# Rework of who splits and stores the feed-forward operands for the last down-projection block, with new step positions for operand splits, tail weight loads and gate-phase loads

A Trainium2 kernel in Tile, reviewed for correctness before it was run.

## The reference

~~~python
import math
import jax, jax.numpy as jnp
from jax import lax
import numpy as np
D_MODEL = 1024
BATCH = 1
SEQ = 1024
DEPTH = 1
N_META = 16
BLOCK = 128
META_PAD = BLOCK - N_META
RET_HEADS = 4
RET_DK = D_MODEL // 8
RET_DV = D_MODEL // 4
DIFF_HEADS = 8
DIFF_HD = D_MODEL // 16
DIFF_VD = 2 * DIFF_HD
CONV_WIDTH = D_MODEL
CONV_K = 3
N_BRANCH = 3
BRANCH_W = D_MODEL
D_FF = 4 * D_MODEL
EPS = 1e-6
NEG_INF = -1e30
IN_WIDTHS = (RET_HEADS * RET_DK, RET_HEADS * RET_DK, RET_HEADS * RET_DV, RET_HEADS * RET_DV,
             2 * DIFF_HEADS * DIFF_HD, 2 * DIFF_HEADS * DIFF_HD, DIFF_HEADS * DIFF_VD,
             CONV_WIDTH, CONV_WIDTH, CONV_WIDTH, N_BRANCH * D_MODEL)
D_IN = sum(IN_WIDTHS)
kernel_name = "hybrid_retention_diffattn_shortconv_block"
def rms_norm(x, w):
    xf = x.astype(jnp.float32)
    y = xf * lax.rsqrt(jnp.mean(xf * xf, axis=-1, keepdims=True) + EPS)
    return (y * w.astype(jnp.float32)).astype(x.dtype)
def head_layer_norm(y):
    yf = y.astype(jnp.float32)
    mu = jnp.mean(yf, axis=-1, keepdims=True)
    var = jnp.mean(jnp.square(yf - mu), axis=-1, keepdims=True)
    return ((yf - mu) * lax.rsqrt(var + EPS)).astype(y.dtype)
def pad_front(t, n):
    return jnp.pad(t, [(0, 0), (n, 0)] + [(0, 0)] * (t.ndim - 2))
def column_bounds():
    bounds, start = [], 0
    for w in IN_WIDTHS:
        bounds.append((start, start + w))
        start += w
    return bounds
def retention(q, k, v):
    b = q.shape[0]
    dt = q.dtype
    k = k * (RET_DK ** -0.5)
    q, k, v = (pad_front(t, META_PAD) for t in (q, k, v))
    nc = q.shape[1] // BLOCK
    def chunks(t):
        return t.reshape(b, nc, BLOCK, RET_HEADS, t.shape[-1]).transpose(1, 0, 3, 2, 4)
    log_g = jnp.log1p(-jnp.exp2(-5.0 - jnp.arange(RET_HEADS, dtype=jnp.float32)))
    i = jnp.arange(BLOCK, dtype=jnp.float32)
    dist = i[:, None] - i[None, :]
    intra = jnp.where(dist >= 0, jnp.exp(log_g[:, None, None] * jnp.maximum(dist, 0.0)), 0.0).astype(dt)
    q_decay = jnp.exp(log_g[:, None] * (i + 1.0)).astype(dt)
    k_decay = jnp.exp(log_g[:, None] * (BLOCK - 1.0 - i)).astype(dt)
    s_decay = jnp.exp(log_g * BLOCK).astype(dt)
    def step(state, qkv):
        qc, kc, vc = qkv
        scores = jnp.einsum('bhid,bhjd->bhij', qc, kc) * intra
        out = (jnp.einsum('bhij,bhjv->bhiv', scores, vc)
               + jnp.einsum('bhid,bhdv->bhiv', qc * q_decay[:, :, None], state))
        state = state * s_decay[:, None, None] + jnp.einsum('bhjd,bhjv->bhdv', kc * k_decay[:, :, None], vc)
        return state, out
    s0 = jnp.zeros((b, RET_HEADS, RET_DK, RET_DV), dt)
    _, out = lax.scan(step, s0, (chunks(q), chunks(k), chunks(v)))
    out = out.transpose(1, 0, 3, 2, 4).reshape(b, nc * BLOCK, RET_HEADS, RET_DV)
    return out[:, META_PAD:]
def diff_attention(q, k, v, lam, subln_w, lam_init):
    b = q.shape[0]
    q, k, v = (pad_front(t, META_PAD) for t in (q, k, v))
    p = q.shape[1]
    nb = p // BLOCK
    kt = k.transpose(0, 2, 3, 1, 4)
    vt = v.transpose(0, 2, 1, 3)
    qb = q.reshape(b, nb, BLOCK, DIFF_HEADS, 2, DIFF_HD).transpose(1, 0, 3, 4, 2, 5)
    slopes = jnp.exp2(-8.0 / DIFF_HEADS * (jnp.arange(DIFF_HEADS, dtype=jnp.float32) + 1.0))
    kpos = jnp.arange(p)
    scale = DIFF_HD ** -0.5
    def block(args):
        qblk, bi = args
        qpos = bi * BLOCK + jnp.arange(BLOCK)
        dist = (qpos[:, None] - kpos[None, :]).astype(jnp.float32)
        valid = (dist >= 0) & (kpos[None, :] >= META_PAD)
        logits = (jnp.einsum('bhmqd,bhmkd->bhmqk', qblk, kt, preferred_element_type=jnp.float32) * scale
                  - slopes[:, None, None, None] * dist)
        probs = jax.nn.softmax(jnp.where(valid, logits, NEG_INF), axis=-1)
        attn = probs[:, :, 0] - lam * probs[:, :, 1]
        return jnp.einsum('bhqk,bhkv->bhqv', attn.astype(vt.dtype), vt)
    out = lax.map(block, (qb, jnp.arange(nb)))
    out = out.transpose(1, 0, 3, 2, 4).reshape(b, p, DIFF_HEADS, DIFF_VD)[:, META_PAD:]
    return rms_norm(out, subln_w) * (1.0 - lam_init)
def short_conv(u, w):
    return lax.conv_general_dilated(
        u, w[:, None, :].astype(u.dtype), window_strides=(1,), padding=[(CONV_K - 1, 0)],
        dimension_numbers=('NWC', 'WIO', 'NWC'), feature_group_count=u.shape[-1])
def hybrid_layer(x, layer, norm1_w, w_in, conv_w, lam_vecs, subln_w, w_branch, w_out, norm2_w, w_up, w_down):
    b, l, _ = x.shape
    h = rms_norm(x, norm1_w)
    (rq, rk, rv, rg, dq, dk, dv, cb, cc, cx, gates) = [h @ w_in[:, s:e] for s, e in column_bounds()]
    ret = retention(rq.reshape(b, l, RET_HEADS, RET_DK), rk.reshape(b, l, RET_HEADS, RET_DK),
                    rv.reshape(b, l, RET_HEADS, RET_DV))
    ret = head_layer_norm(ret).reshape(b, l, BRANCH_W) * jax.nn.silu(rg)
    lam_init = 0.8 - 0.6 * math.exp(-0.3 * layer)
    lv = lam_vecs.astype(jnp.float32)
    lam = jnp.exp(jnp.sum(lv[0] * lv[1])) - jnp.exp(jnp.sum(lv[2] * lv[3])) + lam_init
    diff = diff_attention(dq.reshape(b, l, DIFF_HEADS, 2, DIFF_HD), dk.reshape(b, l, DIFF_HEADS, 2, DIFF_HD),
                          dv.reshape(b, l, DIFF_HEADS, DIFF_VD), lam, subln_w, lam_init).reshape(b, l, BRANCH_W)
    conv = cb * short_conv(cc * cx, conv_w)
    g = jax.nn.sigmoid(gates.astype(jnp.float32)).astype(x.dtype).reshape(b, l, N_BRANCH, D_MODEL)
    merged = (g[:, :, 0] * (ret @ w_branch[0]) + g[:, :, 1] * (diff @ w_branch[1])
              + g[:, :, 2] * (conv @ w_branch[2]))
    x = x + merged @ w_out
    u = jnp.square(jax.nn.relu(rms_norm(x, norm2_w) @ w_up))
    return x + u @ w_down
def setup_inputs(seed: int = 0) -> dict:
    key = jax.random.key(seed)
    ks = jax.random.split(key, 13)
    nrm = jax.random.normal
    f32 = jnp.float32
    return {
        "x": nrm(ks[0], (BATCH, SEQ, D_MODEL), f32),
        "meta_tokens": nrm(ks[1], (N_META, D_MODEL), f32),
        "norm1_w": 1.0 + 0.02 * nrm(ks[2], (DEPTH, D_MODEL), f32),
        "w_in": nrm(ks[3], (DEPTH, D_MODEL, D_IN), f32) * D_MODEL ** -0.5,
        "conv_w": nrm(ks[4], (DEPTH, CONV_K, CONV_WIDTH), f32) * CONV_K ** -0.5,
        "diff_lambda": 0.1 * nrm(ks[5], (DEPTH, 4, DIFF_HD), f32),
        "diff_subln_w": 1.0 + 0.02 * nrm(ks[6], (DEPTH, DIFF_VD), f32),
        "w_branch": nrm(ks[7], (DEPTH, N_BRANCH, BRANCH_W, D_MODEL), f32) * BRANCH_W ** -0.5,
        "w_out": nrm(ks[8], (DEPTH, D_MODEL, D_MODEL), f32) * D_MODEL ** -0.5,
        "norm2_w": 1.0 + 0.02 * nrm(ks[9], (DEPTH, D_MODEL), f32),
        "w_up": nrm(ks[10], (DEPTH, D_MODEL, D_FF), f32) * D_MODEL ** -0.5,
        "w_down": nrm(ks[11], (DEPTH, D_FF, D_MODEL), f32) * D_FF ** -0.5,
        "final_norm_w": 1.0 + 0.02 * nrm(ks[12], (D_MODEL,), f32),
    }
def reference(x, meta_tokens, norm1_w, w_in, conv_w, diff_lambda, diff_subln_w, w_branch, w_out,
              norm2_w, w_up, w_down, final_norm_w):
    b = x.shape[0]
    meta = jnp.broadcast_to(meta_tokens.astype(x.dtype)[None], (b, N_META, D_MODEL))
    h = jnp.concatenate([meta, x], axis=1)
    for layer in range(DEPTH):
        h = hybrid_layer(h, layer, norm1_w[layer], w_in[layer], conv_w[layer], diff_lambda[layer],
                         diff_subln_w[layer], w_branch[layer], w_out[layer], norm2_w[layer],
                         w_up[layer], w_down[layer])
    return rms_norm(h[:, N_META:], final_norm_w)
_drawn_inputs = setup_inputs
def setup_inputs(seed=0):
    import zlib
    import numpy as np
    out = dict(_drawn_inputs(seed))
    spreads = {}
    factors = {'diff_subln_w': 7.148, 'norm2_w': 3.545, 'final_norm_w': 2.875}
    for name, (base, spread) in spreads.items():
        noise = np.random.default_rng([zlib.crc32(name.encode()), seed]).standard_normal(out[name].shape)
        drawn = base * np.exp(spread * noise) if base else spread * noise
        out[name] = __import__('jax').numpy.asarray(drawn.astype(out[name].dtype))
    for name, factor in factors.items():
        out[name] = (out[name] * factor).astype(out[name].dtype)
    return out
~~~

## The kernel before

This version passed the check below.

Parts that the change does not touch are left out, as marked.

~~~python
import math
from contextlib import ExitStack, nullcontext
import numpy as np
import concourse.bacc as bacc
import concourse.bass as bass
import concourse.tile as tile
from concourse import mybir
from concourse._compat import with_exitstack
from concourse.bass_utils import run_bass_kernel_spmd
F32 = mybir.dt.float32
F32R = mybir.dt.float32r
I32 = mybir.dt.int32
AF = mybir.ActivationFunctionType
ALU = mybir.AluOpType
P = 128
D = 1024
SEQ = 1024
META = 16
T = SEQ + META
KT = D // P
FF = 4 * D
EPS = 1e-6
NEG = -1e30
LAM_INIT = 0.8 - 0.6 * math.exp(-0.3 * 0)
RH = 4
DH = 8
G_RQ, G_RK, G_RV, G_RG = 0, 4, 8, 16
G_DQ, G_DK, G_DV = 24, 32, 40
G_CB, G_CC, G_CX, G_GATE = 48, 56, 64, 72
CH_ALL = ((0, 348), (348, 346), (694, 346))
CH_TOK = ((META, 512), (META + 512, 512))
CH_CONV = ((META - 2, 342), (META + 340, 342), (META + 682, 342))
V_N1, V_N2, V_FN, V_CONV, V_SUB = 0, 8, 16, 24, 48
R_GK, R_KD, R_KM, R_S, R_S2 = 0, 4, 8, 12, 16
C_Z, C_ID, C_MASK, C_RT = 0, T, T + P, T + 2 * P
C_W = T + 2 * P + 20
SLOTS = {"H": 16, "A": 6, "Q": 4, "B": 4, "S": 2, "C": 8, "t2": 7, "R": 1}
PSB = {"mm": 3, "s": 2, "t": 2, "o": 1}
TCK = dict(schedule_with_timeline_sim=True)
TURNS = ("mm", "s", "t", "mm", "s", "t", "mm")
LOE = (0, 1)
SQP = (2,)
SQL = 0
VL = 2
HP = 0
LAG = 1
POOLF = ((1, 2, 3, 5, 6, 7), (1, 3, 5, 7), (1, 5))
TAIL = ((0, 512), (512, 256), (768, 256))
ATT_WAITS = (0, 0, 1, 1, 1, 2, 2, 2, 1, 1, 2, 2)
RET_WAITS = (2, 1, 2, 1, 2, 1, 2, 1, 2)
# ... lines 51 to 61 left out
def trunk_kernel(ctx: ExitStack, tc, x, w_in, w_branch, w_out, w_up, w_down, w_down2, w_down3, vecs, lam_in, consts, y):
    nc = tc.nc
    PSUM = bass.MemoryType.PSUM
    mixers, gates = ExitStack(), ExitStack()
    cp = ctx.enter_context(tc.tile_pool(name="cp", bufs=1, side="left"))
    sm = mixers.enter_context(tc.tile_pool(name="sm", bufs=6, side="left"))
    ap = mixers.enter_context(tc.tile_pool(name="ap", bufs=1, side="left"))
    sp = mixers.enter_context(tc.tile_pool(name="sp", bufs=1, side="left"))
    xp = gates.enter_context(tc.tile_pool(name="xp", bufs=1, side="right"))
    wp = gates.enter_context(tc.tile_pool(name="wp", bufs=3, side="right"))
    ps = gates.enter_context(tc.tile_pool(name="ps", bufs=1, space=PSUM))
    dp = ctx.enter_context(tc.tile_pool(name="dp", bufs=1, space=bass.MemoryType.DRAM))
    uid = [0]
    def slot(tag, shape, dt=F32):
        uid[0] += 1
        return (xp if tag in ("H", "R", "t2") else sp).tile(shape, dt, tag=tag, bufs=SLOTS[tag], name=f"{tag}{uid[0]}")
    def bank(tag):
        uid[0] += 1
        return ps.tile([P, 512], F32, tag=tag, bufs=PSB[tag], name=f"p{tag}{uid[0]}")
    def small(shape, tag, dt=F32, bufs=4):
        uid[0] += 1
        return sm.tile(shape, dt, tag=tag, bufs=bufs, name=f"{tag}{uid[0]}")
    def dram(shape):
        uid[0] += 1
        return dp.tile(shape, F32, tag=f"d{uid[0]}", name=f"d{uid[0]}")
# ... lines 87 to 90 left out
    cst = ap.tile([P, C_W], F32, name="cst")
    vec = cp.tile([P, 49], F32, name="vec")
    onesr = cp.tile([P, P], F32R, name="onesr")
    epst = cp.tile([P, 1], F32, name="epst")
    wsub = cp.tile([P, 1], F32, name="wsub")
    nlam = cp.tile([P, 1], F32, name="nlam")
    ma = [ap.tile([96, 256], F32R, name=f"ma{i}") for i in range(1)]
    vm = [ap.tile([96, P], F32R, name=f"vm{i}") for i in range(2)]
    ident = cst[:, C_ID:C_ID + P]
    mask = cst[:, C_MASK:C_MASK + P]
    zb = cst[:, C_Z:C_Z + T]
    def rt(col, h, n=P):
        return cst[0:n, C_RT + col + h:C_RT + col + h + 1]
    with tc.high_priority():
        a.preload_act_table_set("natural_log_exp_and_others")
    v.memset(epst, EPS)
    ones = f32(onesr)
    v.memset(ones, 1.0)
    for t in ma + vm:
        v.memset(f32(t), 0.0)
    def split(src, hi, lo, eng=None):
        a.copy(out=hi, in_=src)
        (eng or v).tensor_tensor(out=lo, in0=src, in1=f32(hi), op=ALU.subtract)
    HW = D // 2
    def weights(src, tag=None, lo_eng=nc.gpsimd):
        out = []
        with tc.high_priority():
            for z in range(2):
                uid[0] += 1
                raw = wp.tile([P, HW], F32, tag="raw", name=f"raw{uid[0]}")
                nc.sync.dma_start(out=raw, in_=src[:, z * HW:(z + 1) * HW])
                if tag is None:
                    hi = wp.tile([P, HW], F32R, tag="whi", name=f"whi{uid[0]}")
                    lo = wp.tile([P, HW], F32R, tag="wlo", name=f"wlo{uid[0]}")
                else:
                    both = slot(tag, [P, 2, HW], F32R)
                    hi, lo = both[:, 0], both[:, 1]
                split(raw, hi, lo, lo_eng)
                out.append((hi, lo))
        return out
    def kstep(pt, wt, xs, i, c0, w, start, stop):
        hi, lo = wt[i // 4]
        s = slice((i % 4) * P, (i % 4 + 1) * P)
        xh, xl = xs[i]
        nc.tensor.matmul(pt, lhsT=hi[:, s], rhs=xh[:, c0:c0 + w], start=start, stop=False)
        nc.tensor.matmul(pt, lhsT=hi[:, s], rhs=xl[:, c0:c0 + w], start=False, stop=False)
        nc.tensor.matmul(pt, lhsT=lo[:, s], rhs=xh[:, c0:c0 + w], start=False, stop=stop)
    turns = ["mm"]
    spin = [0]
    def next_bank():
        spin[0] += 1
        return bank(turns[spin[0] % len(turns)])
    def gemm(wt, xs, c0, w):
        pt = next_bank()[:, 0:w]
        n = len(xs)
        for i in range(n):
            kstep(pt, wt, xs, i, c0, w, i == 0, i == n - 1)
        return pt
    def gemm2(wt, xs):
        pts = [next_bank() for _ in range(2)]
        n = len(xs)
        for i in range(n):
            for j in range(2):
# ... lines 154 to 166 left out
    def load_x(ks):
        with tc.high_priority():
            for k in ks:
                nc.sync.dma_start(out=xr[k], in_=x[:, k, :])
    H = [(slot("H", [P, T], F32R), slot("H", [P, T], F32R)) for _ in range(KT)]
    R = slot("R", [P, T])
    def first_groups(g0, g1):
        load_x(range(0, 1))
        with tc.high_priority():
            nc.sync.dma_start(out=vec, in_=vecs)
        wts = [weights(w_in[g0], lo_eng=nc.vector if LOE[0] else nc.gpsimd)]
        load_x(range(1, 3))
# ... lines 179 to 181 left out
        def step(j, i):
            for (c0, w), pt in zip(CH_ALL, pts[j]):
                kstep(pt[:, 0:w], wts[j], H, i, c0, w, i == 0, i == KT - 1)
        def squares(k):
# ... lines 186 to 195 left out
        for k in range(KT - SQL, KT):
            squares(k)
        for (c0, w), tag in zip(CH_ALL, ("o", "t", "o")):
            c = slice(c0, c0 + w)
            ssq = bank(tag)[:, 0:w]
            v.tensor_tensor(out=xr[0][:, c], in0=xr[0][:, c], in1=xr[KT - 1][:, c], op=ALU.add)
            nc.tensor.matmul(ssq, lhsT=ones, rhs=xr[0][:, c], start=True, stop=True)
            with tc.high_priority() if HP > 1 else nullcontext():
                rstd_from(ssq, D, R[:, c], slot("t2", [P, w]))
        for k in range(KT - VL, KT):
            step(1, k)
        return [[pt[:, 0:w] for (c0, w), pt in zip(CH_ALL, pp)] for pp in pts]
    def scaled(out, pt, c0, w):
        v.tensor_tensor(out=out, in0=pt, in1=R[:, c0:c0 + w], op=ALU.mult)
    def lambdas():
        lamt = slot("t2", [P, 320])
        nc.sync.dma_start(out=lamt[:, 0:256], in_=lam_in)
        lp = lamt[:, 256:320]
        ls = small([P, 4], "ls", bufs=1)
# ... lines 215 to 218 left out
        v.tensor_tensor(out=nlam, in0=ls[:, 3:4], in1=ls[:, 2:3], op=ALU.subtract)
        v.tensor_scalar(out=nlam, in0=nlam, scalar1=-LAM_INIT, scalar2=None, op0=ALU.add)
        v.tensor_scalar(out=wsub, in0=vec[:, V_SUB:V_SUB + 1], scalar1=1.0 - LAM_INIT, scalar2=None, op0=ALU.mult)
    dT, cT, rT = (dram([P, KT, SEQ]) for _ in range(3))
    def meta_stack(dst, src, first, scale=None):
        n = src.shape[-1]
        hi_rows = (0, 64) if first else (0, 32)
# ... lines 226 to 292 left out
    def diff_attn(h, ops):
# ... lines 294 to 297 left out
        def logits(b, m, st):
# ... lines 299 to 323 left out
            return pt
        def combine(p0, p1, st):
            rs = small([P, 2], "rs")
            v.reciprocal(out=rs, in_=st)
# ... lines 328 to 478 left out
    def ret_core(h, ops, yt):
# ... lines 480 to 524 left out
        for c in range(8):
# ... lines 526 to 542 left out
            if c % 2 == 1:
# ... lines 544 to 557 left out
                for _ in range(4):
                    v.tensor_tensor(out=tt, in0=rr, in1=rr, op=ALU.mult)
                    v.scalar_tensor_tensor(out=tt, in0=tt, scalar=-0.5, in1=av, op0=ALU.mult, op1=ALU.mult)
                    v.scalar_tensor_tensor(out=rr, in0=tt, scalar=1.5, in1=rr, op0=ALU.add, op1=ALU.mult)
                v.tensor_scalar(out=rr, in0=rr, scalar1=rt(R_S, h), scalar2=None, op0=ALU.mult)
                for j in range(2):
                    v.tensor_scalar(out=ysb[:, j], in0=ysb[:, j], scalar1=mv[:, j, 0:1], scalar2=rr[:, j],
                                    op0=ALU.subtract, op1=ALU.mult)
                pend.append((c - 1, ysb))
            yield RET_WAITS[1 + c]
            if c % 2 == 0 and pend:
                turn(*pend.pop(0))
        turn(*pend.pop(0))
    def chain(*gens):
        for g in gens:
            yield from g
    def weave(core, fill):
        for n in core:
            for _ in range(n):
                next(fill, None)
        for _ in fill:
            pass
# ... lines 580 to 583 left out
    for h in range(DH):
        ops = box.pop(0)
        nxt = diff_dense(h + 1, box) if h + 1 < DH else ret_dense(0, box)
        weave(diff_attn(h, ops), chain(nxt, conv(h)))
    prev = None
    for h in range(RH):
        for t in late:
            t()
        late.clear()
        ops = box.pop(0)
        yt = []
        fill = []
        if prev is not None:
            fill.append(ret_gate(h - 1, prev))
        if h + 1 < RH:
# ... lines 599 to 605 left out
    pa = ctx.enter_context(tc.tile_pool(name="pa", side="left", **reuse))
    mp = ctx.enter_context(tc.tile_pool(name="mp", side="left", **reuse))
    RING = {"raw": 10, "w": 5, "t": 6, "g": 3, "k": 2, "X": 16}
    def half(i):
        return slice(i * 512, (i + 1) * 512)
    def temp(tag, shape, dt=F32):
        uid[0] += 1
        return (mp if tag in ("raw", "w") else mq).tile(shape, dt, tag=tag, bufs=RING[tag], name=f"{tag}{uid[0]}")
    def opnd(first, shape):
        uid[0] += 1
        pool, n = (pa, 8) if first else (pb, 6)
        return pool.tile(shape, F32R, tag="op", bufs=n, name=f"op{uid[0]}")
    ORDER = ("B11", "B21", "T1", "B22", "T2", "T3", "T4")
    PLAIN = {"B11": (0, 0), "B21": (1, 0), "B22": (1, 1)}
    BR = ((2, cT), (1, dT), (0, rT))
    GD = {br: dram([P, KT, SEQ]) for br, _ in BR}
    READY = ORDER[:5]
    TD = {br: {n: dram([P, 2, 4, 512] if n in READY else [P, 4, 512]) for n in ORDER} for br, _ in BR}
    def ready(br, k, n, src):
        w = temp("w", [P, 2, 512], F32R)
        split(src, w[:, 0], w[:, 1])
        nc.gpsimd.dma_start(out=TD[br][n][:, :, k], in_=f32(w))
    def branch_sums(br, k):
        src = dict(BR)[br]
        b = {}
        for z in range(2):
            for j in range(2):
                b[z, j] = temp("raw", [P, 512])
                nc.sync.dma_start(out=b[z, j], in_=src[:, 4 * z + k, half(j)])
        for n, zj in PLAIN.items():
            ready(br, k, n, b[zj])
        t1 = temp("raw", [P, 512])
        v.tensor_tensor(out=t1, in0=b[0, 1], in1=b[0, 0], op=ALU.subtract)
        t3, t2, t4 = b[1, 1], b[0, 0], b[1, 0]
        v.tensor_tensor(out=t3, in0=t3, in1=b[0, 1], op=ALU.subtract)
        v.tensor_tensor(out=t2, in0=t2, in1=t3, op=ALU.add)
        v.tensor_tensor(out=t4, in0=t4, in1=t2, op=ALU.subtract)
        for n, t in (("T3", t3), ("T4", t4)):
            nc.gpsimd.dma_start(out=TD[br][n][:, k], in_=t)
        ready(br, k, "T1", t1)
        ready(br, k, "T2", t2)
    turns[:] = TURNS
    last_sig = None
    SET = {}
    sums_todo = [(br, k) for br, _ in BR for k in range(4)]
    for n, (br, f) in enumerate((br, f) for br, _ in BR for f in range(KT)):
        wt = weights(w_in[G_GATE + br * KT + f], lo_eng=v)
        for c0, w in CH_TOK:
            pt = gemm(wt, H, c0, w)
            gt = slot("t2", [P, 512])
            scaled(gt, pt, c0, w)
            last_sig = a.activation(out=gt, in_=gt, func=AF.Sigmoid)
            nc.gpsimd.dma_start(out=GD[br][:, f, c0 - META:c0 - META + w], in_=gt)
        if n % 2 == 1:
            branch_sums(*sums_todo.pop(0))
        if 10 <= n < 18 and n % 2 == 0:
            name = ORDER[(n - 10) // 2]
            SET[name] = [opnd(True, [P, 4, 512]) for _ in range(2)]
            for z in range(2):
                nc.sync.dma_start(out=f32(SET[name][z]), in_=TD[2][name][:, z])
    gates.close()
    pb = ctx.enter_context(tc.tile_pool(name="pb", side="right", **reuse))
    mq = ctx.enter_context(tc.tile_pool(name="mq", side="right", **reuse))
    p8 = ctx.enter_context(tc.tile_pool(name="p8", space=PSUM, **reuse))
    def acc_bank():
        uid[0] += 1
        return p8.tile([P, 512], F32, tag="b", bufs=8, name=f"pb{uid[0]}")
    LP, LL = 2, 3
    steps = []
    work = {}
    fetch = {}
    soon = {}
    def at(table, s, fn):
        table.setdefault(s, []).append(fn)
    class Quad:
        def __init__(self, srcs, nk, B, use, pre=False):
            self.srcs, self.nk, self.B, self.use, self.pre = srcs, nk, B, use, pre
            self.A = [[None, None] for _ in range(7)]
            self.raw = {}
            self.kept = {}
        def fill(self, i):
            for p in range(2):
                t = temp("raw", [P, 512])[:, 0:self.nk * P]
                nc.sync.dma_start(out=t, in_=self.srcs[p][i])
                self.raw[p, i] = t
        def load(self, i):
            if i < 2:
# ... lines 693 to 696 left out
        def op(self, i, p, src):
            w = temp("w", [P, 2, 512], F32R)[:, :, 0:self.nk * P]
            split(src, w[:, 0], w[:, 1])
            self.A[i][p] = (w[:, 0], w[:, 1])
        def prep(self, i, half):
            r = self.raw
            comb = lambda d, x0, x1, o: v.tensor_tensor(out=d, in0=x0, in1=x1, op=o)
            for p in range(2) if half == 0 else ():
                if i == 2:
                    s1 = r[p, 4] = temp("raw", [P, 512])[:, 0:self.nk * P]
                    comb(s1, r[p, 2], r[p, 3], ALU.add)
                elif i == 3:
                    comb(r[p, 4], r[p, 4], r[p, 0], ALU.subtract)
                    comb(r[p, 1], r[p, 1], r[p, 4], ALU.subtract)
                elif i == 5:
                    comb(r[p, 0], r[p, 0], r[p, 2], ALU.subtract)
            self.op(i, half, r[half, (0, 1, 4, 1, 4, 0, 3)[i]])
        def pe(self, i, p):
            if i == 0:
# ... lines 716 to 719 left out
            more = i >= 3
            w, b, nk = self.A[i][p], self.B[ORDER[i]], self.nk
            for k in range(nk):
                s = slice(k * P, (k + 1) * P)
                first = k == 0 and not more
                nc.tensor.matmul(pt, lhsT=w[0][:, s], rhs=b[0][:, k], start=first, stop=False, skip_group_check=True)
                nc.tensor.matmul(pt, lhsT=w[0][:, s], rhs=b[1][:, k], start=False, stop=False, skip_group_check=True)
                nc.tensor.matmul(pt, lhsT=w[1][:, s], rhs=b[0][:, k], start=False, stop=k == nk - 1, skip_group_check=True)
        def keep(self, pt):
            t = temp("t", [P, 512])
            a.copy(out=t, in_=pt)
            return t
        def copy(self, i, p):
            K = self.kept
# ... lines 734 to 741 left out
        def evac(self, i, p):
            K = self.kept
# ... lines 744 to 753 left out
            elif i == 6:
                self.use(p, 1, 0, K["ch", p])
    def open_op(B, name, nk, left):
        if nk == 4:
            B[name] = (opnd(left, [P, 4, 512]), opnd(left, [P, 4, 512]))
        else:
            both = opnd(left, [P, 2, 2, 512])
            B[name] = (both[:, 0], both[:, 1])
    G = nc.gpsimd
    def turn_over(L, B, nk, source, in_parts, left_names):
        def load(name, z):
            if z == 0:
                open_op(B, name, nk, name in left_names)
            G.dma_start(out=f32(B[name][z]), in_=source(name)[:, z])
        whole = []
        for i, name in enumerate(ORDER):
            if name in in_parts:
                for z in range(2):
                    at(fetch, L + i + 1 + z, lambda name=name, z=z: load(name, z))
            else:
                at(fetch, L + i + 1, lambda name=name: whole_load(name))
                whole += [(name, k) for k in range(nk)]
        def whole_load(name):
            open_op(B, name, nk, name in left_names)
            G.dma_start(out=f32(B[name][1]), in_=source(name))
        def split_op(name, k):
            oh, ol = B[name]
            split(f32(ol[:, k]), oh[:, k], ol[:, k])
        n0 = 7 - len(whole) // nk
        for n, (name, k) in enumerate(whole):
            at(work, L + n0 + 3 + n // 3 * (1 if nk == 4 else 2), lambda name=name, k=k: split_op(name, k))
    def product_step(q, i):
        steps.append((lambda: q.load(i), lambda p: q.prep(i, p), lambda p: q.pe(i, p), lambda p: q.evac(i, p), lambda p: q.copy(i, p)))
    def pairs_of(w, quad):
        return [[w[2 * p + r][:, half(z)] for r in range(2) for z in range(2)] for p in (2 * quad, 2 * quad + 1)]
    M = {}
    FIRST = ORDER[:4]
    SETS = {2: SET, 1: {}, 0: {}}
    for n, (br, _) in enumerate(BR):
        for quad in range(2):
            L = len(steps)
            gt = {}
            def gate_load(r, j, br=br, quad=quad, gt=gt):
                for p in range(2):
                    gt[p, r, j] = temp("g", [P, 512])
                    nc.sync.dma_start(out=gt[p, r, j], in_=GD[br][:, 4 * quad + 2 * p + r, half(j)])
            def use(p, r, j, src, br=br, quad=quad, gt=gt):
                f = 4 * quad + 2 * p + r
                g = gt[p, r, j]
                if br == 2:
                    M[f, j] = temp("X", [P, 512])
                    v.tensor_tensor(out=M[f, j], in0=src, in1=g, op=ALU.mult)
                else:
                    v.tensor_tensor(out=g, in0=src, in1=g, op=ALU.mult)
                    v.tensor_tensor(out=M[f, j], in0=M[f, j], in1=g, op=ALU.add)
            for s, (r, j) in ((-1, (0, 0)), (2, (0, 1)), (4, (1, 1)), (5, (1, 0))):
                at(fetch, L + s, lambda r=r, j=j, fn=gate_load: fn(r, j))
            q = Quad(pairs_of(w_branch[br * KT:(br + 1) * KT], quad), 4, SETS[br], use)
            for i in range(7):
                product_step(q, i)
        if n < 2:
            nxt = BR[n + 1][0]
            turn_over(L, SETS[nxt], 4, lambda name, nxt=nxt: TD[nxt][name], READY, FIRST)
    def last_load(name):
        open_op(SET, name, 4, False)
        if name in READY:
            for z in range(2):
                G.dma_start(out=f32(SET[name][z]), in_=TD[2][name][:, z])
        else:
            G.dma_start(out=f32(SET[name][1]), in_=TD[2][name])
    def last_split(name):
        oh, ol = SET[name]
        for k in range(4):
            split(f32(ol[:, k]), oh[:, k], ol[:, k])
    for i, name in enumerate(ORDER[4:]):
        at(fetch, i, lambda name=name: last_load(name))
        if name not in READY:
            at(work, 2 + i, lambda name=name: last_split(name))
    MO = {}
    KO = (0, 1, 2, 3, 4, 6, 5, 7)
    def merged(f, js):
        if f not in MO:
            MO[f] = opnd(True, [P, 2, SEQ])
        for j in js:
            split(M[f, j], MO[f][:, 0, half(j)], MO[f][:, 1, half(j)])
    for s, todo in ((3, ((0, (0, 1)), (1, (0, 1)))), (4, ((2, (0, 1)), (3, (0, 1)))), (5, ((4, (0,)), (6, (0,)))),
                    (8, ((4, (1,)), (6, (1,)))), (9, ((5, (1,)), (7, (1,))))):
        for f, js in todo:
            at(work, L + s, lambda f=f, js=js: merged(f, js))
    at(soon, L + 7, lambda: [merged(f, (0,)) for f in (5, 7)])
    S0 = len(steps)
    X2 = {}
    xd = dram([P, KT, SEQ])
    xin, sq, acc, R2 = {}, {}, {}, {}
    class Out:
# ... lines 849 to 851 left out
        def load(self):
            self.raw = [temp("raw", [P, 512]) for _ in range(2)]
            for z in range(2):
                nc.sync.dma_start(out=self.raw[z], in_=w_out[self.f][:, half(z)])
        def load_x(self):
            self.x = temp("g", [P, 512])
            nc.sync.dma_start(out=self.x, in_=x[:, self.f, META + self.j * 512:META + self.j * 512 + 512])
        def prep(self, z):
            w = temp("w", [P, 2, 512], F32R)
            split(self.raw[z], w[:, 0], w[:, 1])
            self.w.append(w)
        def pe(self, p):
            if p == 0:
                self.pt = acc_bank()
            for n in range(4 * p, 4 * p + 4):
                k = KO[n]
                wt, s = self.w[k // 4], slice(k % 4 * P, k % 4 * P + P)
                mh, ml = MO[k][:, 0, half(self.j)], MO[k][:, 1, half(self.j)]
                nc.tensor.matmul(self.pt, lhsT=wt[:, 0, s], rhs=mh, start=n == 0, stop=False)
                nc.tensor.matmul(self.pt, lhsT=wt[:, 0, s], rhs=ml, start=False, stop=False)
                nc.tensor.matmul(self.pt, lhsT=wt[:, 1, s], rhs=mh, start=False, stop=n == 7)
        def evac(self, p):
            if p == 0:
                return
            f, j = self.f, self.j
            xc = X2[f, j] = temp("X", [P, 512])
            v.tensor_tensor(out=xc, in0=self.pt, in1=self.x, op=ALU.add)
            if f == 0:
                acc[j] = temp("k", [P, 512])
                a.activation(out=acc[j], in_=xc, func=AF.Square)
            else:
                sq[j] = temp("t", [P, 512])
                a.activation(out=sq[j], in_=xc, func=AF.Square)
                if f < KT - 1:
                    v.tensor_tensor(out=acc[j], in0=acc[j], in1=sq[j], op=ALU.add)
        def store(self):
            G.dma_start(out=xd[:, self.f, half(self.j)], in_=X2[self.f, self.j])
    for j in range(2):
        for f in range(KT):
            o = Out(j, f)
            s = len(steps)
            at(fetch, s - 2, o.load_x)
            at(fetch, s + 1, o.store)
            steps.append((o.load, o.prep, o.pe, o.evac, lambda p: None))
    def token_scale(j):
        ssq = acc_bank()
        nc.tensor.matmul(ssq, lhsT=ones, rhs=acc[j], start=True, stop=False)
        nc.tensor.matmul(ssq, lhsT=ones, rhs=sq[j], start=False, stop=True)
        R2[j] = rstd_from(ssq, D, temp("k", [P, 512]), temp("t", [P, 512]))
    US = {}
    U_LEFT = ORDER[3:]
# ... lines 903 to 908 left out
    def up_ops(name, src, ks):
        if name not in US:
            open_op(US, name, 4, name in U_LEFT)
        for k in ks:
            split(blk(*src, k), US[name][0][:, k], US[name][1][:, k])
    def up_plain(name, ks):
        for k in ks:
            normalise(*PLAIN[name], k)
        up_ops(name, PLAIN[name], ks)
    def differ(dst, x0, x1, ks=range(4)):
        for k in ks:
            v.tensor_tensor(out=blk(*dst, k), in0=blk(*x0, k), in1=blk(*x1, k), op=ALU.subtract)
    def up_t1(ks):
        for k in ks:
            normalise(0, 1, k)
        differ((0, 1), (0, 1), (0, 0), ks)
        up_ops("T1", (0, 1), ks)
    E0 = len(steps)
    mid = {S0 + 9: lambda: token_scale(0), E0: lambda: token_scale(1)}
    for n, name in enumerate(ORDER[:2]):
        for z in range(2):
            at(work, S0 + 10 + 2 * n + z, lambda name=name, z=z: up_plain(name, (2 * z, 2 * z + 1)))
    def up_norm(name):
        for k in range(4):
            normalise(*PLAIN[name], k)
    for n, fn in ((1, lambda: up_t1((0, 1))), (2, lambda: up_t1((2, 3))), (3, lambda: up_norm("B22")),
                  (4, lambda: up_ops("B22", (1, 1), range(4))), (5, lambda: differ((1, 1), (1, 1), (0, 1))),
                  (6, lambda: up_ops("T2", (1, 1), range(4))), (6, lambda: differ((0, 0), (1, 1), (0, 0))),
                  (7, lambda: up_ops("T3", (0, 0), range(4))), (7, lambda: differ((1, 0), (1, 0), (1, 1))),
                  (8, lambda: up_ops("T4", (1, 0), range(4)))):
        at(work, E0 + n, fn)
    BLOCKS = ((0, 4), (4, 4), (8, 4), (12, 2))
    U_READY = ("B11", "B21")
    UD = [{name: dram([P, 2, n, 512] if name in U_READY else [P, n, 512]) for name in ORDER} for _, n in BLOCKS]
    UL = [dram([P, SEQ]) for _ in range(4)]
    FIRST_U = ["g", "g", "g", "k"]
    now = [0]
    def up_use(pair):
        U = {}
        def put(dst, src):
            at(fetch, now[0] + 1, lambda: G.dma_start(out=dst, in_=src))
        def store(name, *src):
            for b, (p0, n) in enumerate(BLOCKS):
                if p0 <= pair < p0 + n:
                    if len(src) == 1:
                        put(UD[b][name][:, pair - p0], src[0])
                    else:
                        for z in range(2):
                            put(UD[b][name][:, z, pair - p0], src[z])
        def use(p, r, j, src):
            if pair in (4, 5) and (r, j) == (0, 0):
                u = src
            else:
                u = temp(FIRST_U[pair] if pair < 4 and (r, j) == (0, 0) else "X", [P, 512])
            U[r, j] = u
            a.activation(out=u, in_=src, func=AF.Relu)
            a.activation(out=u, in_=u, func=AF.Square)
            if pair >= 14:
                put(UL[2 * (pair - 14) + r][:, half(j)], u)
                return
            if (r, j) == (1, 1):
                store("B22", u)
            if (r, j) == (1, 0):
                at(work, now[0] + 3 + 3 * p, sums)
        def sums():
            t3, t2, t4 = (temp("X", [P, 512]) for _ in range(3))
            v.tensor_tensor(out=t3, in0=U[1, 1], in1=U[0, 1], op=ALU.subtract)
            v.tensor_tensor(out=t2, in0=t3, in1=U[0, 0], op=ALU.add)
            v.tensor_tensor(out=U[0, 1], in0=U[0, 1], in1=U[0, 0], op=ALU.subtract)
            v.tensor_tensor(out=t4, in0=U[1, 0], in1=t2, op=ALU.subtract)
            for name, t in (("T1", U[0, 1]), ("T3", t3), ("T2", t2), ("T4", t4)):
                store(name, t)
            for name in U_READY:
                u, h = U[PLAIN[name]], temp("X", [P, 512])
                split(u, h.bitcast(F32R), u.bitcast(F32R))
                store(name, h, u)
        return use
    ups = []
    for q in range(8):
        uses = [up_use(p) for p in (2 * q, 2 * q + 1)]
        ups.append(Quad(pairs_of(w_up, q), 4, US, lambda p, r, j, src, uses=uses: uses[p](p, r, j, src), pre=q < 3))
    for q, i in [(q, i) for q in range(3) for i in range(2)] + [(q, i) for q in range(3) for i in range(2, 7)] + \
            [(q, i) for q in range(3, 8) for i in range(7)]:
        product_step(ups[q], i)
    DS = [{} for _ in BLOCKS]
    D0 = len(steps)
    XR = {}
    def load_res(p, r, j):
        XR[2 * p + r, j] = temp("X", [P, 512])
        nc.sync.dma_start(out=XR[2 * p + r, j], in_=xd[:, 2 * p + r, half(j)])
    for quad in range(2):
        for s, (r, j) in ((-2, (0, 0)), (-1, (1, 1)), (0, (0, 1)), (2, (1, 0))):
            for p in range(2):
                at(fetch, D0 + 7 * quad + s, lambda p=2 * quad + p, r=r, j=j: load_res(p, r, j))
    def down_use(p, r, j, src):
        xc = XR[2 * p + r, j]
        v.tensor_tensor(out=xc, in0=src, in1=xc, op=ALU.add)
    for b, (p0, nk) in enumerate(BLOCKS):
        turn_over(len(steps) - 7, DS[b], nk, lambda name, b=b: UD[b][name], U_READY, U_LEFT)
        for quad in range(2):
            srcs = []
            for fp in (2 * quad, 2 * quad + 1):
                w = w_down[4 * b + fp] if nk == 4 else w_down2[fp]
                srcs.append([w[:, (2 * r + z) * nk * P:(2 * r + z + 1) * nk * P] for r in range(2) for z in range(2)])
            q = Quad(srcs, nk, DS[b], lambda p, r, j, src, quad=quad: down_use(2 * quad + p, r, j, src))
            for i in range(7):
                product_step(q, i)
    us, wts = [], []
    def last_u(j):
        both = opnd(True, [P, 2, SEQ])
        G.dma_start(out=f32(both[:, 1]), in_=UL[j])
        us.append((both[:, 0], both[:, 1]))
    def last_u_split(j):
        for i in range(2):
            split(f32(us[j][1][:, half(i)]), us[j][0][:, half(i)], us[j][1][:, half(i)])
    def last_w(fp):
        w = opnd(False, [P, 2, 2, HW])
        pair = []
        for z in range(2):
            raw = temp("raw", [P, HW])
            nc.sync.dma_start(out=raw, in_=w_down3[fp][:, z * HW:(z + 1) * HW])
            split(raw, w[:, z, 0], w[:, z, 1])
            pair.append((w[:, z, 0], w[:, z, 1]))
        wts.append(pair)
    N = len(steps)
    for j in range(4):
        at(fetch, N - 12 + j, lambda j=j: last_u(j))
        at(work, N - 9 + 2 * j, lambda j=j: last_u_split(j))
        at(work, (N - 8 + 2 * j) if j < 3 else N, lambda j=j: last_w(j))
    with tc.issue_after(getattr(last_sig, "ins", last_sig)):
        a.preload_act_table_set("natural_log_exp_and_others")
    with tc.manual_schedule():
        for s in range(-LL, N + 2):
            now[0] = s
            if 0 < s <= N:
                steps[s - 1][4](1)
                steps[s - 1][3](0)
                steps[s - 1][3](1)
            for fn in soon.get(s, ()):
                fn()
            if 0 <= s < N:
                steps[s][2](0)
                if s in mid:
                    mid[s]()
                steps[s][2](1)
            if 0 <= s + LP < N:
                steps[s + LP][1](0)
            if 0 <= s < N:
                steps[s][4](0)
            if 0 <= s + LP < N:
                steps[s + LP][1](1)
            for fn in work.get(s, ()):
                fn()
            if 0 <= s + LL < N:
                steps[s + LL][0]()
            for fn in fetch.get(s, ()):
                fn()
    def last_down(c0, w):
        acc = None
        j, c = c0 // 512, slice(c0 % 512, c0 % 512 + w)
        for f in range(KT):
            pt = acc_bank()[:, 0:w]
            for i in range(4):
                kstep(pt, [wts[f // 2][f % 2]], us, i, c0, w, i == 0, i == 3)
            xc = XR[f, j][:, c]
            v.tensor_tensor(out=xc, in0=pt, in1=xc, op=ALU.add)
            sq = temp("t", [P, w])
            a.activation(out=sq, in_=xc, func=AF.Square)
            if f == 0:
# ... lines 1078 to 1082 left out
        ssq = acc_bank()[:, 0:w]
        nc.tensor.matmul(ssq, lhsT=ones, rhs=acc, start=True, stop=False)
        nc.tensor.matmul(ssq, lhsT=ones, rhs=sq, start=False, stop=True)
        r = rstd_from(ssq, D, temp("t", [P, w]), temp("t", [P, w]))
        n = 2
        for k2 in range(KT // n):
            ot = f32(opnd(False, [P, n, w]))
            for k in range(n):
                eng = nc.gpsimd if (n * k2 + k) % 8 in POOLF[TAIL.index((c0, w))] else v
                eng.tensor_tensor(out=ot[:, k], in0=XR[n * k2 + k, j][:, c], in1=r, op=ALU.mult)
            nc.sync.dma_start(out=y[:, n * k2:n * k2 + n, c0:c0 + w], in_=ot)
            yield
    pieces = [last_down(c0, w) for c0, w in TAIL]
    for _ in range(KT):
        next(pieces[0])
    for done, cur in zip(pieces, pieces[1:]):
        for f in range(KT):
            next(cur)
            if f >= LAG:
                next(done, None)
        for _ in done:
            pass
    for _ in pieces[-1]:
        pass
def shape_consts():
    i = np.arange(P, dtype=np.float64)[:, None]
    j = np.arange(T, dtype=np.float64)[None, :]
    dist = META + 7 * P + i - j
    z = np.where(dist >= 0, -dist, NEG)
    ident = np.eye(P)
    mask = (np.arange(P)[None, :] >= np.arange(P)[:, None]).astype(np.float64)
    cols = np.zeros((P, 20))
    r = np.arange(P, dtype=np.float64)
# ... lines 1116 to 1127 left out
def kernel(x, meta_tokens, norm1_w, w_in, conv_w, diff_lambda, diff_subln_w, w_branch, w_out,
# ... lines 1129 to 1154 left out
    aps = [nc.dram_tensor(k, t.shape, F32, kind="ExternalInput").ap() for k, t in arrays.items()]
    out = nc.dram_tensor("y", (P, KT, SEQ), F32, kind="ExternalOutput").ap()
# ... lines 1157 to 1162 left out
~~~

## The change

The change moves the hi/lo splitting of the last feed-forward block and of the last four activation tiles to the producing side. They are stored to DRAM already in two parts and are loaded ready for the matmul. That frees Scalar and Vector time near the end, so the tail weights are loaded and split earlier. The remaining operand splits follow a hand-balanced list of steps, and gate-phase branch loads queue behind the current weight load on the sync engine.

~~~diff
--- before.py
+++ after.py
@@ -111,15 +111,16 @@
     def split(src, hi, lo, eng=None):
         a.copy(out=hi, in_=src)
         (eng or v).tensor_tensor(out=lo, in0=src, in1=f32(hi), op=ALU.subtract)
     HW = D // 2
+    last_load = [None]
     def weights(src, tag=None, lo_eng=nc.gpsimd):
         out = []
         with tc.high_priority():
             for z in range(2):
                 uid[0] += 1
                 raw = wp.tile([P, HW], F32, tag="raw", name=f"raw{uid[0]}")
-                nc.sync.dma_start(out=raw, in_=src[:, z * HW:(z + 1) * HW])
+                last_load[0] = nc.sync.dma_start(out=raw, in_=src[:, z * HW:(z + 1) * HW])
                 if tag is None:
                     hi = wp.tile([P, HW], F32R, tag="whi", name=f"whi{uid[0]}")
                     lo = wp.tile([P, HW], F32R, tag="wlo", name=f"wlo{uid[0]}")
                 else:
@@ -655,15 +656,16 @@
             gt = slot("t2", [P, 512])
             scaled(gt, pt, c0, w)
             last_sig = a.activation(out=gt, in_=gt, func=AF.Sigmoid)
             nc.gpsimd.dma_start(out=GD[br][:, f, c0 - META:c0 - META + w], in_=gt)
-        if n % 2 == 1:
-            branch_sums(*sums_todo.pop(0))
-        if 10 <= n < 18 and n % 2 == 0:
-            name = ORDER[(n - 10) // 2]
-            SET[name] = [opnd(True, [P, 4, 512]) for _ in range(2)]
-            for z in range(2):
-                nc.sync.dma_start(out=f32(SET[name][z]), in_=TD[2][name][:, z])
+        with tc.issue_after(getattr(last_load[0], "ins", last_load[0])):
+            if n % 2 == 1:
+                branch_sums(*sums_todo.pop(0))
+            if 10 <= n < 18 and n % 2 == 0:
+                name = ORDER[(n - 10) // 2]
+                SET[name] = [opnd(True, [P, 4, 512]) for _ in range(2)]
+                for z in range(2):
+                    nc.sync.dma_start(out=f32(SET[name][z]), in_=TD[2][name][:, z])
     gates.close()
     pb = ctx.enter_context(tc.tile_pool(name="pb", side="right", **reuse))
     mq = ctx.enter_context(tc.tile_pool(name="mq", side="right", **reuse))
     p8 = ctx.enter_context(tc.tile_pool(name="p8", space=PSUM, **reuse))
@@ -778,11 +780,11 @@
             G.dma_start(out=f32(B[name][1]), in_=source(name))
         def split_op(name, k):
             oh, ol = B[name]
             split(f32(ol[:, k]), oh[:, k], ol[:, k])
-        n0 = 7 - len(whole) // nk
-        for n, (name, k) in enumerate(whole):
-            at(work, L + n0 + 3 + n // 3 * (1 if nk == 4 else 2), lambda name=name, k=k: split_op(name, k))
+        turns = [5] + [6] * 3 + [7] * 2 + [8] * 2 + [9] * 2 + [10] * 4 + [11] * 6
+        for n, (name, k) in zip(turns[len(turns) - len(whole):], whole):
+            at(work, L + n, lambda name=name, k=k: split_op(name, k))
     def product_step(q, i):
         steps.append((lambda: q.load(i), lambda p: q.prep(i, p), lambda p: q.pe(i, p), lambda p: q.evac(i, p), lambda p: q.copy(i, p)))
     def pairs_of(w, quad):
         return [[w[2 * p + r][:, half(z)] for r in range(2) for z in range(2)] for p in (2 * quad, 2 * quad + 1)]
@@ -938,24 +940,28 @@
                   (8, lambda: up_ops("T4", (1, 0), range(4)))):
         at(work, E0 + n, fn)
     BLOCKS = ((0, 4), (4, 4), (8, 4), (12, 2))
     U_READY = ("B11", "B21")
-    UD = [{name: dram([P, 2, n, 512] if name in U_READY else [P, n, 512]) for name in ORDER} for _, n in BLOCKS]
-    UL = [dram([P, SEQ]) for _ in range(4)]
+    U_PARTS = [U_READY if n == 4 else ORDER for _, n in BLOCKS]
+    UD = [{name: dram([P, 2, n, 512] if name in U_PARTS[b] else [P, n, 512]) for name in ORDER} for b, (_, n) in enumerate(BLOCKS)]
+    UL = [dram([P, 2, SEQ]) for _ in range(4)]
     FIRST_U = ["g", "g", "g", "k"]
     now = [0]
     def up_use(pair):
         U = {}
         def put(dst, src):
             at(fetch, now[0] + 1, lambda: G.dma_start(out=dst, in_=src))
-        def store(name, *src):
-            for b, (p0, n) in enumerate(BLOCKS):
-                if p0 <= pair < p0 + n:
-                    if len(src) == 1:
-                        put(UD[b][name][:, pair - p0], src[0])
-                    else:
-                        for z in range(2):
-                            put(UD[b][name][:, z, pair - p0], src[z])
+        b = min(pair // 4, 3)
+        def in_parts(u, dst):
+            h = temp("X", [P, 512])
+            split(u, h.bitcast(F32R), u.bitcast(F32R))
+            put(dst(0), h)
+            put(dst(1), u)
+        def store(name, u):
+            if name in U_PARTS[b]:
+                in_parts(u, lambda z: UD[b][name][:, z, pair - 4 * b])
+            else:
+                put(UD[b][name][:, pair - 4 * b], u)
         def use(p, r, j, src):
             if pair in (4, 5) and (r, j) == (0, 0):
                 u = src
             else:
@@ -963,11 +969,11 @@
             U[r, j] = u
             a.activation(out=u, in_=src, func=AF.Relu)
             a.activation(out=u, in_=u, func=AF.Square)
             if pair >= 14:
-                put(UL[2 * (pair - 14) + r][:, half(j)], u)
+                at(work, now[0] + 1, lambda: in_parts(u, lambda z: UL[2 * (pair - 14) + r][:, z, half(j)]))
                 return
-            if (r, j) == (1, 1):
+            if (r, j) == (1, 1) and "B22" not in U_PARTS[b]:
                 store("B22", u)
             if (r, j) == (1, 0):
                 at(work, now[0] + 3 + 3 * p, sums)
         def sums():
@@ -975,14 +981,12 @@
             v.tensor_tensor(out=t3, in0=U[1, 1], in1=U[0, 1], op=ALU.subtract)
             v.tensor_tensor(out=t2, in0=t3, in1=U[0, 0], op=ALU.add)
             v.tensor_tensor(out=U[0, 1], in0=U[0, 1], in1=U[0, 0], op=ALU.subtract)
             v.tensor_tensor(out=t4, in0=U[1, 0], in1=t2, op=ALU.subtract)
-            for name, t in (("T1", U[0, 1]), ("T3", t3), ("T2", t2), ("T4", t4)):
+            for name, t in (("T1", U[0, 1]), ("T3", t3), ("T2", t2), ("T4", t4), ("B11", U[0, 0]), ("B21", U[1, 0])):
                 store(name, t)
-            for name in U_READY:
-                u, h = U[PLAIN[name]], temp("X", [P, 512])
-                split(u, h.bitcast(F32R), u.bitcast(F32R))
-                store(name, h, u)
+            if "B22" in U_PARTS[b]:
+                store("B22", U[1, 1])
         return use
     ups = []
     for q in range(8):
         uses = [up_use(p) for p in (2 * q, 2 * q + 1)]
@@ -1003,9 +1007,9 @@
     def down_use(p, r, j, src):
         xc = XR[2 * p + r, j]
         v.tensor_tensor(out=xc, in0=src, in1=xc, op=ALU.add)
     for b, (p0, nk) in enumerate(BLOCKS):
-        turn_over(len(steps) - 7, DS[b], nk, lambda name, b=b: UD[b][name], U_READY, U_LEFT)
+        turn_over(len(steps) - 7, DS[b], nk, lambda name, b=b: UD[b][name], U_PARTS[b], U_LEFT)
         for quad in range(2):
             srcs = []
             for fp in (2 * quad, 2 * quad + 1):
                 w = w_down[4 * b + fp] if nk == 4 else w_down2[fp]
@@ -1015,13 +1019,10 @@
                 product_step(q, i)
     us, wts = [], []
     def last_u(j):
         both = opnd(True, [P, 2, SEQ])
-        G.dma_start(out=f32(both[:, 1]), in_=UL[j])
+        G.dma_start(out=f32(both), in_=UL[j])
         us.append((both[:, 0], both[:, 1]))
-    def last_u_split(j):
-        for i in range(2):
-            split(f32(us[j][1][:, half(i)]), us[j][0][:, half(i)], us[j][1][:, half(i)])
     def last_w(fp):
         w = opnd(False, [P, 2, 2, HW])
         pair = []
         for z in range(2):
@@ -1032,10 +1033,9 @@
         wts.append(pair)
     N = len(steps)
     for j in range(4):
         at(fetch, N - 12 + j, lambda j=j: last_u(j))
-        at(work, N - 9 + 2 * j, lambda j=j: last_u_split(j))
-        at(work, (N - 8 + 2 * j) if j < 3 else N, lambda j=j: last_w(j))
+        at(work, (N - 16 + j) if j < 3 else N - 1, lambda j=j: last_w(j))
     with tc.issue_after(getattr(last_sig, "ins", last_sig)):
         a.preload_act_table_set("natural_log_exp_and_others")
     with tc.manual_schedule():
         for s in range(-LL, N + 2):
~~~

## The check

The check is the build for the chip, then a run in the instruction-level simulator with its race detector on. The run must end, and the outputs must be finite and agree with the reference within bounds. The ways it can end:

A. it passes
B. a data race: two accesses to the same memory (SBUF, PSUM or DRAM) that nothing orders, a PSUM bank conflict among them
C. a semaphore race: a wait that different increments can meet, or an increment or clear that is not ordered with a wait and can change what the wait sees
D. deadlock or hang: instructions wait on each other for ever, whether the build finds the cycle, the simulator stops, or the run times out
E. NaN or inf turns up in an output or on the way
F. wrong values: finite, but they differ from the reference by more than the check allows
G. a read of memory that was never written or still holds another tile's data, or an access out of bounds
H. the build refuses the kernel: no space, an operand or instruction that the hardware rules do not allow, or a check of the builder such as low-precision accumulation
I. the chip stops the program with an error

## The review, before the run

**Names.** `last_load = [None]` is later rebound by `def last_load(name)` in the same function. The gate loop, the last caller of `weights`, runs before that, so both uses see the right object. `turns` inside `turn_over` is local and does not touch the list behind `next_bank`. Safe.

**issue_after.** The sync DMAs in the block gain an edge to a weight load traced earlier. No weight load depends on `branch_sums`, so there is no cycle.

**Split steps.** `turns` has 20 entries.
- For nk=4 down blocks T1 splits at L+5..6 and is needed at L+9. B22 splits at L+7..8 (needed L+10), T2 at L+9..10 (L+11), T3 at L+10..11 (L+12), T4 at L+11 (L+13). Fetches are at L+3..L+7, all earlier.
- Branch sets take the last 8 entries, also in time.
- For the nk=2 block `whole` is empty and the slice is empty.

**Layouts and values.** `UD[3][name]` is `[P,2,2,512]`, and `[:, z]` matches `both[:, z]`. `UL` is `[P,2,SEQ]` and matches `f32(both)`. `sums` forms t3, t2, T1 and t4 before any in-place split, and B22 is split last. DRAM writes precede their reads by many steps. Safe.

**Operand slots.** In `pb`, block 3 holds three of six slots, so `last_w(0..2)` fit. `last_w(3)` at N-1 takes one freed by B11 after N-7. In `pa`, four last-block operands plus four `last_u` fit in eight.

**X ring (16).** At D0-4 ten X tiles are live: eight from pairs 12 and 13, two from pairs 14 and 15. `sums` adds t3, t2, t4 and seven `h` tiles, making 20, and pairs 14 and 15 add two more. The stores that free them sit in the next step's fetch on the gpsimd queue. Scalar would stall on them, but those DMAs need only earlier splits and PE steps, so other engines can drain it. The existing `g` ring (3) already relies on such a cross-engine wait. Tight but not a proven cycle.

**Raw ring (10): the least trusted place.** A non-pre `Quad` keeps r0..r3 for two products, eight tiles. `prep(2, 0)` adds `s1 = r[p, 4] = temp("raw", ...)` for both p, making ten.
- r1 is last used in `prep(3)`.
- r4 is last used in `prep(4)`.
- r0 and r2 are last used in `prep(5)`.
- r3 is last used in `prep(6)`.

With LP = 2, a quad starting at S holds all ten from the prep of step S until the prep of S+1.

The final block's quads start at N-14 and N-7. The old `last_w` steps N-8, N-6, N-4 meet 8, 8 and 2 live tiles, so two more fit each time, and N-7 was never used. The new steps are `N - 16 + j`:
- N-16: four live (some loads still to come), plus two. Fits.
- N-15: eight live, plus two. Fits exactly.
- N-14: work runs after both prep halves, so ten are live. `last_w(2)` needs an eleventh.

This stall cannot drain. The sync DMA into `raw` waits for a slot. The first slot to come free is r1's, after the combine and split in `prep(3)` at N-13. Under `tc.manual_schedule()` Scalar and Vector keep code order, so `split(raw, w[:, z, 0], w[:, z, 1])` of `last_w(2)` comes before that `prep(3)`. The split waits for the DMA, the DMA waits for `prep(3)`, and `prep(3)` waits behind the split. The build should find this cycle. Only free reordering of Scalar and Vector inside the manual schedule would avoid it.

**PSUM and numerics.** Banks, accumulation flags and product order are untouched. Moving a split to the producer gives the same hi and lo bits.

Chances: A 14%, B 1%, C 1%, D 78%, E 1%, F 2%, G 1%, H 2%, I 0%.
Forecast: D

## The result

The version deadlocked.

~~~text
DeadlockException: Deadlock detected!
Tile X3391_19587 (needed by I-19588, InstTensorCopy from kernel.py::112) is waiting for a slot of tag 'X' of pool 'mq' (bufs=16); all of that tag's slots are held by X3282_18975, X3303_19110, X3309_19152, X3322_19209, X3371_19477, X3372_19481, X3377_19521, X3378_19523, X3381_19529, X3382_19532, X3385_19571, X3386_19572, X3387_19573, X3388_19578, X3389_19581, X3390_19584.
If the tiles on a line above must be live at the same time, raise bufs= for their tag or give some of them another tag.
  line 1157, in kernel: with tile.TileContext(nc, **TCK) as tc:
~~~

## The repair

A later version passed the same check. Against the failing version:

~~~diff
--- before.py
+++ after.py
@@ -969,19 +969,19 @@
             U[r, j] = u
             a.activation(out=u, in_=src, func=AF.Relu)
             a.activation(out=u, in_=u, func=AF.Square)
             if pair >= 14:
                 at(work, now[0] + 1, lambda: in_parts(u, lambda z: UL[2 * (pair - 14) + r][:, z, half(j)]))
                 return
             if (r, j) == (1, 1) and "B22" not in U_PARTS[b]:
                 store("B22", u)
             if (r, j) == (1, 0):
-                at(work, now[0] + 3 + 3 * p, sums)
+                at(work, now[0] + 3 + (2 if pair >= 12 else 3) * p, sums)
         def sums():
             t3, t2, t4 = (temp("X", [P, 512]) for _ in range(3))
             v.tensor_tensor(out=t3, in0=U[1, 1], in1=U[0, 1], op=ALU.subtract)
             v.tensor_tensor(out=t2, in0=t3, in1=U[0, 0], op=ALU.add)
             v.tensor_tensor(out=U[0, 1], in0=U[0, 1], in1=U[0, 0], op=ALU.subtract)
             v.tensor_tensor(out=t4, in0=U[1, 0], in1=t2, op=ALU.subtract)
             for name, t in (("T1", U[0, 1]), ("T3", t3), ("T2", t2), ("T4", t4), ("B11", U[0, 0]), ("B21", U[1, 0])):
                 store(name, t)
             if "B22" in U_PARTS[b]:
@@ -995,19 +995,19 @@
             [(q, i) for q in range(3, 8) for i in range(7)]:
         product_step(ups[q], i)
     DS = [{} for _ in BLOCKS]
     D0 = len(steps)
     XR = {}
     def load_res(p, r, j):
         XR[2 * p + r, j] = temp("X", [P, 512])
         nc.sync.dma_start(out=XR[2 * p + r, j], in_=xd[:, 2 * p + r, half(j)])
     for quad in range(2):
-        for s, (r, j) in ((-2, (0, 0)), (-1, (1, 1)), (0, (0, 1)), (2, (1, 0))):
+        for s, (r, j) in ((0, (0, 0)), (2, (0, 1)), (3, (1, 1)), (4, (1, 0))):
             for p in range(2):
                 at(fetch, D0 + 7 * quad + s, lambda p=2 * quad + p, r=r, j=j: load_res(p, r, j))
     def down_use(p, r, j, src):
         xc = XR[2 * p + r, j]
         v.tensor_tensor(out=xc, in0=src, in1=xc, op=ALU.add)
     for b, (p0, nk) in enumerate(BLOCKS):
         turn_over(len(steps) - 7, DS[b], nk, lambda name, b=b: UD[b][name], U_PARTS[b], U_LEFT)
         for quad in range(2):
             srcs = []
@@ -1028,19 +1028,19 @@
         for z in range(2):
             raw = temp("raw", [P, HW])
             nc.sync.dma_start(out=raw, in_=w_down3[fp][:, z * HW:(z + 1) * HW])
             split(raw, w[:, z, 0], w[:, z, 1])
             pair.append((w[:, z, 0], w[:, z, 1]))
         wts.append(pair)
     N = len(steps)
     for j in range(4):
         at(fetch, N - 12 + j, lambda j=j: last_u(j))
-        at(work, (N - 16 + j) if j < 3 else N - 1, lambda j=j: last_w(j))
+        at(work, (N - 8 + 2 * j) if j < 3 else N, lambda j=j: last_w(j))
     with tc.issue_after(getattr(last_sig, "ins", last_sig)):
         a.preload_act_table_set("natural_log_exp_and_others")
     with tc.manual_schedule():
         for s in range(-LL, N + 2):
             now[0] = s
             if 0 < s <= N:
                 steps[s - 1][4](1)
                 steps[s - 1][3](0)
                 steps[s - 1][3](1)
~~~

## Which parts matter

Each of these was run through the same check:

- only the part of the repair at lines 978 to 978 (from `at(work, now[0] + 3 + 3 * p, sums)`) of the failing version: deadlocked ("DeadlockException: Deadlock detected! / Tile raw3688_21517 (needed by I-21518, InstDMACopy from kernel.py::1030) is waiting for a slot of tag 'raw' of pool 'mp' (bufs=10); all of that tag's slots are held by raw3659_21377, raw3660_21379, raw3668_21430, raw3669_21432, raw3676_21479, raw3677_21481, raw3678_21483, raw3679_21485, raw3683_21506, raw3684_21508. / If the tiles on a line above must be live at the same time, raise bufs= for their tag or give some of them another tag.")
- only the part of the repair at lines 1004 to 1004 (from `for s, (r, j) in ((-2, (0, 0)), (-1, (1, 1)), (0, (0, 1)), (2, (1, 0))`) of the failing version: deadlocked, as before
- only the part of the repair at lines 1037 to 1037 (from `at(work, (N - 16 + j) if j < 3 else N - 1, lambda j=j: last_w(j))`) of the failing version: deadlocked, as before
- the repair without its part at lines 978 to 978 (from `at(work, now[0] + 3 + 3 * p, sums)`) of the failing version: deadlocked, as before
- the repair without its part at lines 1004 to 1004 (from `for s, (r, j) in ((-2, (0, 0)), (-1, (1, 1)), (0, (0, 1)), (2, (1, 0))`) of the failing version: passed the check
- the repair without its part at lines 1037 to 1037 (from `at(work, (N - 16 + j) if j < 3 else N - 1, lambda j=j: last_w(j))`) of the failing version: deadlocked ("DeadlockException: Deadlock detected! / Tile raw3688_21517 (needed by I-21518, InstDMACopy from kernel.py::1030) is waiting for a slot of tag 'raw' of pool 'mp' (bufs=10); all of that tag's slots are held by raw3659_21377, raw3660_21379, raw3668_21430, raw3669_21432, raw3676_21479, raw3677_21481, raw3678_21483, raw3679_21485, raw3683_21506, raw3684_21508. / If the tiles on a line above must be live at the same time, raise bufs= for their tag or give some of them another tag.")

## Why

There are two slot deadlocks. The first to be reported is in tag `X` (16 slots).

**The X ring.** The change makes `sums` split seven operands for pairs 12 and 13, because `U_PARTS[3]` is the whole of `ORDER`. Each split takes `h = temp("X", [P, 512])`. One `sums` now takes ten X tiles, three `t` and seven `h`. Before, it took five.

The second quad from the end of the up-projection starts at D0-14. Its `use(p, 1, 0, ...)` runs at D0-7. By `at(work, now[0] + 3 + 3 * p, sums)`, pair 12 sums at D0-4 and pair 13 at D0-1.

The tool's list fits pair 13, reading the tile numbers in code order:
- X3282, X3303, X3309 and X3322 are its four `U` tiles.
- X3371/X3372 and X3381/X3382 are results of pairs 14 and 15, whose `in_parts` stand later in the work lists.
- X3377 and X3378 lie two numbers apart (19521, 19523), one tile and one DMA each. They are the `load_res` tiles of D0-2.
- X3385 to X3387 are `t3`, `t2`, `t4`. X3388 to X3390 are the `h` of T1, T3 and T2.

That is 10 + 3 + 3 = 16. X3391 is the `h` of T4, and its first write I-19588 is `a.copy(out=hi, in_=src)`. With five tiles the same place held at most 15.

Too many tiles is not fatal by itself. At D0-4 pairs 12 and 13 hold eight X tiles and `sums` adds ten, yet that step is unchanged in a version that passed. There Pool reaches the stores at fetch D0-3 while Scalar waits.

The stores of D0-1 stand in fetch D0, behind `whole_load` of T4 (L+7 = D0). Its tile is in `pa`, where the first write of `B["B22"][0]`, a Scalar copy at work D0, comes earlier in code. Tiles of one tag are first written in code order, so T4's load waits for that copy. The copy stands behind I-19588 on Scalar. I-19588 needs a slot: fourteen of the sixteen holders are freed by stores behind T4's load, and the two `load_res` tiles are held until the tail. This closing edge is read from the code; the message does not print it.

**The raw ring.** With only line 978 repaired, the build stops at raw3688, needed by the DMA of `last_w`. Counting back: raw3683 and raw3684 are the two `s1` tiles of `prep(2, 0)`, numbers 3685 and 3686 are the two `w` tiles, 3687 is the `opnd`, and 3688 is the first `raw` of `last_w`. That is `last_w(2)` at N-14. The quad's eight loaded tiles and two `s1` hold all ten slots. The first is freed by `prep(3)` at N-13, behind the waiting split on Vector and Scalar.

**The repair.** Line 978 moves pair 13's `sums` to D0-2. There four `U` tiles, two results of pairs 14/15 and ten new tiles make exactly 16. Its stores move to fetch D0-1, ahead of T4's load. Line 1037 returns `last_w` to the steps it had before the change. Each cures one ring: without either, the build deadlocks on that ring.

Line 1004, which delays `load_res`, is not needed: the repair without it passed. Alone it did not help: at D0-1 8 + 10 still exceeds 16, and the stores still stand behind T4's load. The new `turns` list, the `issue_after` block and the new layouts stay in the version that passed.

`Quad.load` and most of `evac` are left out, so the steps of the middle `use` calls are inferred from the tile numbers. Which single edges the tool found is not shown.

## On a chip

No program reaches the chip, because the build refuses the schedule. If these orders were emitted, engines would wait on each other for ever in the raw ring, which the Trainium skill's page "Debugging Trainium Hangs" lists as an unsatisfiable set of dependencies; the harm rests on that page and on the code, and no run on a chip is shown.

## The review in hindsight

The letter was right, and the `raw` cycle of `last_w(2)` at N-14 is real: the run with only line 978 repaired stops there, and its tile numbers match the review's count of ten. It is the second fault, however. The build stopped first in the `X` ring.

The review looked at that ring and let it go: "Tight but not a proven cycle." It counted only D0-4, pair 12's turn, where the ring does drain. `now[0] + 3 + 3 * p` puts pair 13 at D0-1, and that trip was not counted. There ten tiles were held before `sums` added ten more.

The reason given, "those DMAs need only earlier splits and PE steps", was not checked against the Pool queue at D0. T4's `whole_load` stands there in front of the stores, and its place in the `pa` tag follows a Scalar copy at work D0. Listing fetch D0 and the first writes of tag `op` would have shown it before any run.

## What to carry to other kernels

When a change makes a helper take more tiles of a ring, count the ring at every step where the helper runs, not only the first. Where the count exceeds the slots, find the instruction that frees a slot and walk its queue backwards; one trip may drain while a later trip has a load in front that waits on the stalled engine. A deadlock message may name one ring of several, so after fixing it recount every other ring whose timing the same change moved: here curing `X` uncovered `raw`.
